# A change to a kernel

A Trainium2 kernel in raw Bass. Each change is traced through the code before it is run; then its result is given, and at the end why.

## The inputs

From the reference program:

~~~python
D_MODEL = 1024
BATCH = 1
SEQ = 256
DEPTH = 2
N_A_LAYERS = DEPTH // 2
N_B_LAYERS = DEPTH - N_A_LAYERS
RMS_EPS = 1e-6
RET_HEADS = D_MODEL // 256
RET_QK_DIM = D_MODEL // RET_HEADS
RET_V_DIM = 2 * D_MODEL // RET_HEADS
RET_IN_WIDTH = 6 * D_MODEL
RET_CHUNK = 128
RET_ROT_BASE = 10000.0
GN_EPS = 1e-6
ATT_HEADS = 16
ATT_HEAD_DIM = D_MODEL // ATT_HEADS
DIL_GROUPS = ((128, 1), (512, 4), (2048, 16))
N_GROUPS = 3
ATT_BLOCK = 128
ROPE_THETA = 500000.0
ROPE_DIMS = ATT_HEAD_DIM // 4
Q_WIDTH = N_GROUPS * ATT_HEADS * ATT_HEAD_DIM
D_FF = 2816
CONV_WIDTH = 3
MEM_LEN = 256
EPS = 1e-6
GLA_HEADS = 4
GLA_DV = 96
GLA_DK = 48
GLA_QK = GLA_HEADS * GLA_DK
GLA_WIDTH = GLA_HEADS * GLA_DV
GLA_GATE_RANK = 16
GLA_TAU = 16.0
GLA_CHUNK = 64
CONV_WIDTH_2 = 256
CONV_K = 3
MLA_HEADS = 6
MLA_NOPE = 64
MLA_ROPE = 32
MLA_V = 64
MLA_Q_RANK = 256
MLA_KV_RANK = 256
MLA_WIDTH = MLA_HEADS * MLA_V
ROPE_BASE = 10000.0
Q_BLOCK = 128
D_MIX = GLA_WIDTH + CONV_WIDTH_2 + MLA_WIDTH
def setup_inputs(seed=0):
    out = dict(first_inputs(seed))
    for name, value in second_inputs(seed + 1).items():
        if name != "x":
            out[name + "_2"] = value
    return out
def setup_inputs(seed=0):
    import zlib
    import numpy as np
    out = dict(_drawn_inputs(seed))
    spreads = {}
    factors = {'kv_norm': 3.264,
     'norm_ffn_post': 2.89,
     'ffn_conv_b': 2.833,
     'norm_mix_2': 4.492,
     'gla_b_gate_2': 44.078,
     'gla_norm_2': 64.0,
     'mla_q_norm_2': 8.0,
     'mla_kv_norm_2': 8.0,
     'norm_xattn_2': 29.041,
     'norm_mem_2': 27.652,
     'norm_final_2': 7.945}
    for name, (base, spread) in spreads.items():
        noise = np.random.default_rng([zlib.crc32(name.encode()), seed]).standard_normal(out[name].shape)
        drawn = base * np.exp(spread * noise) if base else spread * noise
        out[name] = __import__('jax').numpy.asarray(drawn.astype(out[name].dtype))
    for name, factor in factors.items():
        out[name] = (out[name] * factor).astype(out[name].dtype)
    return out
~~~

## The kernel

This version passes the check below. Parts that the changes do not touch are left out, as marked.

~~~python
from contextlib import ExitStack
import numpy as np
import concourse.bass as bass
from concourse import mybir
ALU = mybir.AluOpType
ACT = mybir.ActivationFunctionType
F32 = mybir.dt.float32
F32R = mybir.dt.float32r
I32 = mybir.dt.int32
AX_X = mybir.AxisListType.X
P = 128
SEQ = 256
NT = SEQ // P
D = 1024
KD = D // P
DEPTH = 2
RET_HEADS, RET_QK, RET_V = 4, 256, 512
RET_KT = RET_HEADS * RET_V // P
ATT_HEADS, ATT_HD, GROUPS = 16, 64, ((128, 1), (512, 4), (2048, 16))
# ... lines 20 to 41 left out
MQK = NOPE + MROPE
# ... lines 43 to 47 left out
EPS = 1e-6
# ... lines 49 to 52 left out
CUT = np.cumsum((0,) + SPLITS)
CW = 2048
# ... lines 55 to 59 left out
def weight_blocks():
# ... lines 61 to 89 left out
    part = lambda *ps: np.concatenate([r(CUT[p], CUT[p + 1]) for p in ps])
# ... lines 91 to 110 left out
        step = 2 if kind == "out" else KD if len(cols) * KD <= CW else 4
# ... lines 112 to 116 left out
COLS = {}
# ... lines 118 to 159 left out
    after = (same & (tok[:, None] > tok[None, :])).astype(f)
# ... lines 161 to 163 left out
def hybrid_stack(nc, x_in, x_cols_in, wstream, cols_d, rows_in, gate_in, mem_in, mem_cols_in, pos_in, ident_d, ret_in, dil_in, sec_in, out):
    chunks, starts, _ = chunk_plan()
# ... lines 166 to 168 left out
    with ctx:
        def sb(name, shape, dt=F32):
            return ctx.enter_context(nc.sbuf_tensor(name, shape, dt))
        def sem(name):
            return ctx.enter_context(nc.semaphore(name))
# ... lines 174 to 177 left out
        xn = sb("xn", [P, NT, D])
# ... lines 179 to 184 left out
        gain_row = sb("gain_row", [P, D])
# ... lines 186 to 193 left out
        sq_sum, rstd, var_eps, half = stat[:, 0:8], stat[:, 8:16], stat[:, 16:24], stat[:, 24:32]
# ... lines 195 to 202 left out
        x_sq, x_rstd, ph_rstd = stat[:, 78:80], stat[:, 80:82], stat[:, 82:84]
# ... lines 204 to 208 left out
        pair = ctx.enter_context(nc.psum_tensor("pair", [P, 2, 2, 512], F32))
# ... lines 210 to 231 left out
        x_cols = first_cols[:, DEPTH * KD:].rearrange("p (k s) -> p k s", k=KD)
        FIRST_X = (0, DEPTH * KD + KD // 2 * SEQ, DEPTH * KD + KD * SEQ)
# ... lines 234 to 269 left out
        ocat = xn[:, :, 0:GV]
        m_oT = [xn[:, a // 2, GV + a % 2 * SEQ:GV + (a % 2 + 1) * SEQ] for a in range(MLA_PAIRS)]
        causal = tables[:, 0:384]
        upto, after = tables[:, 384:512], tables[:, 512:640]
# ... lines 274 to 276 left out
        mem_rows = cut(4096, NT, D)
# ... lines 278 to 281 left out
        e_v = gain_row[:, :].rearrange("p (t c) -> p t c", t=NT)
# ... lines 283 to 294 left out
        half_summed = sem("half_summed")
# ... lines 296 to 303 left out
        hi_ready, lo_ready, chunk_used = sem("hi_ready"), sem("lo_ready"), sem("chunk_used")
        half_used, half_low = sem("half_used"), sem("half_low")
        drained_a = [sem(f"drained_by_act{i}") for i in range(2)]
        drained_v = [sem(f"drained_by_dve{i}") for i in range(2)]
        turned, turned_hi, turned_lo = sem("turned"), sem("turned_hi"), sem("turned_lo")
        ssq_ready, var_ready, rstd_ready = sem("ssq_ready"), sem("var_ready"), sem("rstd_ready")
        x_ssq, x_rstd_ready = sem("x_ssq"), sem("x_rstd_ready")
        rstd_spread, spread_out, phases_out = sem("rstd_spread"), sem("spread_out"), sem("phases_out")
        x_half, gv_ready = sem("x_half"), sem("gv_ready")
        row_hi, row_lo = sem("row_hi"), sem("row_lo")
        rstd_step = sem("rstd_step")
        x_ready, post_ready = sem("x_ready"), sem("post_ready")
        dve_step, act_step = sem("dve_step"), sem("act_step")
# ... lines 317 to 331 left out
        pool_init = sem("pool_init")
        gla_pe, gla_act, gla_dve = sem("gla_pe"), sem("gla_act"), sem("gla_dve")
        conv_act, conv_pool, conv_hi = sem("conv_act"), sem("conv_pool"), sem("conv_hi")
        mem_hi, mem_lo = sem("mem_hi"), sem("mem_lo")
        keys_half = sem("keys_half")
        q_hi, q_lo = sem("q_hi"), sem("q_lo")
        o_split = sem("o_split")
        conv_lo, gate_ready = sem("conv_lo"), sem("gate_ready")
        stored = sem("stored")
        gained, scaled = sem("gained"), sem("scaled")
        class Walk:
            def __init__(self):
                self.chunk = self.block = 0
                self.n = {}
                self.by = [{"a": 0, "v": 0}, {"a": 0, "v": 0}]
            def up(self, what, k=1):
                self.n[what] = self.n.get(what, 0) + k
                return self.n[what]
            def at(self, what):
                return self.n.get(what, 0)
            def next_block(self, reader):
                p = self.block % 2
                before = dict(self.by[p])
                self.block += 1
                self.by[p][reader] += 1
                return p, self.by[p][reader], before
# ... lines 358 to 363 left out
        post_scratch = cut(10000, NT, D)
# ... lines 365 to 378 left out
        def _(sp):
            n = 0
            for c, cuts in enumerate(FIRST_LOADS):
                src = wstream[starts[c]:starts[c] + P * width[c]].rearrange("(p n) -> p n", p=P)
                for i, (a, b) in enumerate(zip(cuts, cuts[1:])):
                    if i == 0 and c < 2:
                        sp.dma_start(first_cols[:, FIRST_X[c]:FIRST_X[c + 1]], x_cols_in[:, FIRST_X[c]:FIRST_X[c + 1]]).then_inc(x_cols_sem[c], 16)
                    sp.dma_start(raw[:, c, a:b], src[:, a:b]).then_inc(w_landed[c] if b == CW else part_in[n], 16)
                    n += b < CW
            def load(c, ahead=0, offset=0):
                if c >= RAW:
                    sp.wait_ge(lo_ready, ahead + (c - RAW + 1))
                src = wstream[bass.ds(offset + starts[c], P * width[c])].rearrange("(p n) -> p n", p=P)
                sp.dma_start(raw[:, c % RAW, 0:width[c]], src).then_inc(w_landed[c % RAW], 16)
            decays = RET_HEADS * SEQ
            sp.dma_start(tables[:, decays:decays + 2 * SEQ], ret_in[:, decays:]).then_inc(turning_in, 16)
            load(RAW)
            for t in range(NT):
                sp.dma_start(x[:, t, :], x_in[t * P:(t + 1) * P, :]).then_inc(x_in_sem[t], 16)
            load(RAW + 1)
            sp.dma_start(tables[:, 0:decays], ret_in[:, 0:decays]).then_inc(ret_tables_in, 16)
            sp.dma_start(ident[:, :], ident_d).then_inc(ident_in, 16)
            load(RAW + 2)
            sp.dma_start(cols[:, :], cols_d).then_inc(cols_in_sem, 16)
            sp.dma_start(wgate[:, :], gate_in).then_inc(small_in, 16)
            sp.dma_start(posi[:, :], pos_in).then_inc(small_in, 16)
            c = RAW + 3
            while c < NCH:
                same = next((n for n in range(c, NCH) if width[n] != width[c]), NCH) - c
                rounds = same // RAW if c >= RAW else 0
                if rounds >= 2:
                    with sp.Fori(0, rounds) as i:
                        for m in range(RAW):
                            load(c + m, i * RAW, i * (RAW * P * width[c]))
                    c += rounds * RAW
# ... lines 414 to 423 stand in the diff
            w = Walk()
            pool.memset(xn[:, 0, 0:P], 1.0).then_inc(seeded, 1)
            pool.memset(half, -0.5).then_inc(pool_init, 1)
            pool.memset(ones, 1.0).then_inc(pool_init, 1)
            pool.memset(g_lr[0:GLA_RANK + 1, :], 1.0).then_inc(pool_init, 1)
            pool.wait_ge(pool_init, 3)
            def inverse_root(out, n, signal, key):
                pool.wait_ge(rstd_step, w.up("step"))
                pool.tensor_tensor(out, var_eps[:, 0:n], half[:, 0:n], ALU.pow).then_inc(signal, 1)
                pool.wait_ge(signal, w.up(key))
            def rsqrt(done, count, sums, out, scale, signal=rstd_ready, key="rstd", eps=EPS):
                n = sums.shape[1]
                pool.wait_ge(done, count)
                pool.tensor_scalar(var_eps[:, 0:n], sums, scale, eps, ALU.mult, ALU.add).then_inc(rstd_step, 1)
                inverse_root(out, n, signal, key)
            def x_rsqrt():
                for t in range(NT):
                    rsqrt(x_ssq, w.up("x_ssq"), x_sq[:, t:t + 1], x_rstd[:, t:t + 1], 1.0 / D, x_rstd_ready, "x_rstd")
            def raw_rsqrt(eps):
                for t in range(NT):
                    pool.wait_ge(x_ssq, w.up("x_ssq"))
                    pool.tensor_scalar(x_var[:, t:t + 1], x_sq[:, t:t + 1], 1.0 / D, EPS, ALU.mult, ALU.add).then_inc(rstd_step, 1)
                    pool.wait_ge(rstd_step, w.up("step"))
                    pool.tensor_tensor(x_rstd[:, t:t + 1], x_var[:, t:t + 1], half[:, 0:1], ALU.pow).then_inc(x_rstd_ready, 1)
                    w.up("x_rstd")
                pool.tensor_scalar(ffn_eps, x_var, eps, None, ALU.mult).then_inc(ffn_eps_ready, 1)
                pool.wait_ge(ffn_eps_ready, w.up("ffn_eps"))
            def post_rsqrt(eps=(D * EPS, D * EPS)):
                for t in range(NT):
                    pool.wait_ge(ssq_ready, w.up("ssq", 2))
                    pool.tensor_scalar(var_eps[:, 0:1], sq_sum[:, 2 * t:2 * t + 1], sq_sum[:, 2 * t + 1:2 * t + 2], eps[t],
                                       ALU.add, ALU.add).then_inc(rstd_step, 1)
                    inverse_root(rstd[:, t:t + 1], 1, rstd_ready, "rstd")
            raw_eps = (ffn_eps[:, 0:1], ffn_eps[:, 1:2])
            def scale_gates(l, first, last):
                for i in range(first, last):
                    pool.wait_ge(gv_ready, l * (FF_TILES - 1) + i)
                    pool.tensor_tensor(f_gate[i % 2], f_u[i % 2][:, 0, :], rstd_row[:, :], ALU.mult).then_inc(gate_scaled, 1)
            def load_gain(row):
                pool.dma_start(gain_row[:, :], rows_in[row].partition_broadcast(P)).then_inc(gain_in, 16)
# ... lines 464 to 468 left out
            def group_rsqrt():
                pool.wait_ge(var_ready, w.up("var"))
                pool.tensor_tensor(var_eps[:, 0:NT], sq_sum[:, 0:NT], ffn_eps, ALU.add).then_inc(rstd_step, 1)
                inverse_root(rstd[:, 0:NT], NT, rstd_ready, "rstd")
            raw_rsqrt(EPS)
# ... lines 474 to 479 left out
            pool.wait_ge(x_ready, w.up("x", NT))
            load_gain(1)
            pool.dma_start(mem_t[1], mem_cols_in).then_inc(mem_in_sem, 16)
            raw_rsqrt(D * EPS)
# ... lines 484 to 487 left out
            pool.wait_ge(x_ready, w.up("x", NT))
# ... lines 489 to 492 left out
            pool.wait_ge(x_ready, w.up("x", NT))
            load_gain(3)
            raw_rsqrt(D * EPS)
# ... lines 496 to 500 left out
            rsqrt(mem_ssq, NT, mem_sq, mem_rstd, 1.0 / D, mem_rstd_ready, "mem_rstd")
            scale_gates(1, 6, 2 * ROPE_AT + 3)
            pool.wait_ge(rope_sin, 2)
            for h in range(MLA_H):
                scale_gates(1, 2 * ROPE_AT + 3 + h, 2 * ROPE_AT + 4 + h)
                for s in (slice(0, MROPE // 2), slice(MROPE // 2, MROPE)):
# ... lines 507 to 510 left out
            for l in range(DEPTH):
                x_rsqrt()
                rsqrt(ssq_ready, w.up("ssq", 2 * NT), sq_sum[:, 0:2 * NT], rstd[:, 0:2 * NT], 1.0 / RANK)
                rsqrt(var_ready, w.up("var"), sq_sum[:, 0:NT * GLA_H], rstd[:, 0:NT * GLA_H], 1.0 / GLA_DV)
# ... lines 515 to 518 left out
                for f in range(2):
                    pool.tensor_scalar(c_o[:, f, :], c_u[:, f, :], cols[:, cw + f * 3 + 2:cw + f * 3 + 3], None, ALU.mult).then_inc(conv_pool, 1)
                    for i, sh in ((1, 1), (0, 2)):
# ... lines 522 to 525 left out
                        pool.tensor_tensor(c_o[:, f, sh:SEQ], c_o[:, f, sh:SEQ], c_tap[:, 0:SEQ - sh], ALU.add).then_inc(conv_pool, 1)
# ... lines 527 to 531 left out
                pool.tensor_tensor(c_o, c_o, c_g, ALU.mult).then_inc(conv_pool, 1)
                w.up("conv")
                if l + 1 < DEPTH:
                    pool.wait_ge(pair_out, (l + 1) * MLA_PAIRS)
                    pool.dma_start(mem_t[l + 4], mem_cols_in).then_inc(mem_in_sem, 16)
                norm_keys(l)
                x_rsqrt()
# ... lines 539 to 545 stand in the diff
            def product(out_ap, lhi, llo, rhi, rlo, first, last):
                pe.matmul(out_ap, lhi, rhi, start=first, stop=False, skip_group_check=True)
                pe.matmul(out_ap, lhi, rlo, start=False, stop=False, skip_group_check=True)
                return pe.matmul(out_ap, llo, rhi, start=False, stop=last, skip_group_check=True)
            def begin_block(reader):
                p, _, before = w.next_block(reader)
                if before["a"]:
                    pe.wait_ge(drained_a[p], before["a"])
                if before["v"]:
                    pe.wait_ge(drained_v[p], before["v"])
# ... lines 556 to 558 left out
            def tokens(reader, hi, lo, k0=0, lhs_ready=None, between=(), tile=in_order, part=None, rows_apart=False):
# ... lines 560 to 562 left out
                first, last = (0, wd) if part is None else (part * wd // 2, (part + 1) * wd // 2)
# ... lines 564 to 566 left out
                while k < left:
# ... lines 568 to 573 left out
                    if rows_apart and k == 0:
                        order = [("high", 0)] + [i for s in range(1, len(ks)) for i in (("high", s), ("low", s - 1))] + [("low", len(ks) - 1)]
                        for which, s in order:
                            sl = slice(s * wd, (s + 1) * wd)
# ... lines 578 to 586 left out
                            if (which, s) == order[-1]:
                                mm.then_inc(chunk_used, 1)
# ... lines 589 to 593 left out
                    for s in range(len(ks)):
                        if c < len(FIRST_PARTS) and s * wd in FIRST_PARTS[c]:
                            pe.wait_ge(part_lo, part_count(c, s * wd))
                        if lhs_ready is not None and s % 2 == 0:
                            lhs_ready(k, k + 2)
                        sl = slice(s * wd + first, s * wd + last)
                        for t in range(NT):
                            mm = product(pair[:, p, t, 0:last - first], tile(hi[:, k0 + k, :], t), tile(lo[:, k0 + k, :], t),
                                         whi[:, slot, sl], wlo[:, slot, sl], k == 0, k == left - 1)
                        k += 1
                        if s == len(ks) - 1:
                            mm.then_inc(half_used if part == 0 else chunk_used, 1)
                        if s % 2 and between:
                            between.pop(0)()
                    w.chunk += part != 0
            def features(reader, hi, lo, k0=0, lhs_ready=None, between=()):
                p = begin_block(reader)
                between = list(between)
                for k in range(0, KD, 4):
# ... lines 613 to 616 left out
                    for s in range(4):
# ... lines 618 to 632 left out
                        if lhs_ready is not None and s % 2 == 0:
                            lhs_ready(k + s, k + s + 2)
                        for f in range(4):
                            sl = slice(s * 512 + f * P, s * 512 + (f + 1) * P)
# ... lines 637 to 640 left out
                        if s == 3:
                            mm.then_inc(chunk_used, 1)
# ... lines 643 to 645 left out
            def up_tile(held=None, between=(), merged=True, acts=(ahl, ahl), rows=None):
# ... lines 647 to 649 left out
                if held is not None:
# ... lines 651 to 654 left out
                if held is not None or rows is not None:
# ... lines 656 to 670 left out
                    mm.then_inc(chunk_used, 1)
# ... lines 672 to 678 left out
                for k in range(KD):
# ... lines 680 to 686 left out
                    if k == KD - 1:
                        mm.then_inc(chunk_used, 1)
# ... lines 689 to 691 left out
            def to_model(hi, lo, tiles, first, last, into=None, between=(), tile_ready=None, second_free=None):
# ... lines 693 to 705 left out
                for i, (s, nb, t) in enumerate(todo):
# ... lines 707 to 716 left out
                    if last and s == len(tiles) - 1 and i < len(todo) - 1:
                        mm.then_inc(half_summed, 1)
                    if i == len(todo) - 1:
                        mm.then_inc(chunk_used, 1)
# ... lines 721 to 724 left out
            def summed_in_pairs(second_free=None):
                into, sums_read[:] = [], []
                for t in range(NT):
                    if t and second_free is not None:
                        p, _, earlier = w.next_block("v")
                        second_free += [(reader[p], earlier[by]) for reader, by in ((drained_a, "a"), (drained_v, "v")) if earlier[by]]
# ... lines 731 to 733 left out
                    sums_read.append((drained_v[p], w.by[p]["v"]))
# ... lines 735 to 743 left out
            def added(t, k):
                if t and k in (0, 2, 4):
                    pe.wait_ge(x_half, w.up("x_half"))
                elif k == 0 or t and k == 6:
                    pe.wait_ge(x_ready, w.up("x"))
            def summed(t, k):
                if t and k == 0:
                    pe.wait_ge(x_half, w.up("x_half"))
                elif k == 0 or t and k == KD // 2:
                    pe.wait_ge(*sums_read[t])
            def seam_keys(seam, *cuts):
# ... lines 755 to 758 left out
                def some(first, last):
                    for k in range(first, last):
# ... lines 761 to 768 left out
                        elif k == KD - 1:
                            mm.then_inc(chunk_used, 1)
# ... lines 771 to 812 left out
            def spread_rows():
                pe.wait_ge(x_rstd_ready, w.up("x_rstd", NT))
# ... lines 815 to 818 left out
            def spread_phases():
                pe.wait_ge(q_lo, 4)
                pe.wait_ge(x_rstd_ready, w.up("x_rstd", NT))
# ... lines 822 to 1001 left out
            quarters = ((0, 0), (0, 1), (1, 0), (1, 1))
# ... lines 1003 to 1020 left out
            def drained(reader):
                p = (w.block - 1) % 2
                return ({"a": drained_a, "v": drained_v}[reader][p], w.by[p][reader])
# ... lines 1024 to 1262 left out
        def _(act):
# ... lines 1264 to 1301 left out
            def post_squares(in_pairs=False):
                first, last = (pair[:, w.next_block("v")[0], :, :] if in_pairs else bank[:, 2 * t:2 * t + 2, :] for t in range(NT))
                scratch = post_scratch[:, :, :].rearrange("p t (n c) -> p t n c", n=2)
                w.chunk += 1
                for t, sums in enumerate((first, last)):
                    for nb in range(2):
                        if t and nb:
                            act.wait_ge(chunk_used, w.chunk)
                        else:
                            act.wait_ge(half_summed, w.up("half"))
                        i = 2 * t + nb
                        act.activation(scratch[:, t, nb, :], sums[:, nb, :], ACT.Square, accum_out=sq_sum[:, i:i + 1]).then_inc(ssq_ready, 1)
# ... lines 1314 to 1325 left out
            def rows_out(dst, gain, each=False, classes=False, keys=None):
                for g in range(KD // 2):
                    if keys is not None and g == 0:
                        act.wait_ge(keys_half, keys + 1)
                    elif keys is not None and g == KD // 4:
                        act.wait_ge(chunk_used, w.chunk + 1)
# ... lines 1332 to 1346 left out
            def x_scale_ready():
                act.wait_ge(x_rstd_ready, w.up("x_rstd", NT))
# ... lines 1349 to 1382 left out
            def ret_cross():
# ... lines 1384 to 1387 left out
                summed_crosses.append((drained_v[p], n))
# ... lines 1389 to 1422 left out
            def ffn(l):
# ... lines 1424 to 1432 left out
                for i in range(FF_TILES):
# ... lines 1434 to 1441 left out
                    elif i < FF_TILES - 1:
                        at = fc + i * 4
                        act.wait_ge(gate_scaled, w.up("gate"))
                        act.activation(f_conv[i % 2], f_gate[i % 2], ACT.Identity,
                                       bias=cols[:, at + 3:at + 4], scale=cols[:, at + 2:at + 3]).then_inc(conv_base, 1)
# ... lines 1447 to 1467 left out
                    if i == FF_TILES - 1:
                        act.wait_ge(drained_v[p], n)
# ... lines 1470 to 1481 left out
            for k in range(KD):
                if k % 2 == 0:
                    act.wait_ge(turned_lo, w.at("turn") - KD // 2 + k // 2 + 1)
                ins = act.activation(in_place(ahi[:, k, :]), by_class(bank[:, k // 2, (k % 2) * SEQ:(k % 2 + 1) * SEQ]), ACT.Copy,
                               scale=cols[:, COLS["norm_mix_pre"] + KD + k:COLS["norm_mix_pre"] + KD + k + 1])
# ... lines 1487 to 1492 left out
            def dil_exp(b, h):
# ... lines 1494 to 1496 left out
                for qt, sl in enumerate((slice(0, DIL_W), slice(DIL_W, 2 * DIL_W))):
                    act.activation(d_p[n % 2][:, sl], d_p[n % 2][:, sl], ACT.Exp, bias=shift[:, qt:qt + 1],
                                   scale=ATT_HD ** -0.5, accum_out=total[:, qt:qt + 1]).then_inc(exp_done, 1)
# ... lines 1500 to 1503 left out
            def read_values(v):
                p, n, _ = w.next_block("a")
                low, high = slice(0, CLS), slice(CLS, P)
                for t in range(NT):
                    act.activation(v[low, t, 0:2 * P], pair[low, p, t, 0:2 * P], ACT.Copy, scale=ph_rstd[low, t:t + 1]).then_inc(act_step, 1)
                    act.activation(v[high, t, :].rearrange("p (a d) -> p a d", a=3)[:, 0:3:2, :],
                                   pair[high, p, t, 0:2 * P].rearrange("p (a d) -> p a d", a=2), ACT.Copy,
                                   scale=ph_rstd[high, t:t + 1]).then_inc(act_step, 1)
                    act.activation(v[high, t, P:2 * P], pair[low, p, t, 2 * P:3 * P], ACT.Copy, scale=ph_rstd[low, t:t + 1]).then_inc(act_step, 1)
# ... lines 1513 to 1570 left out
            def summed(t):
# ... lines 1572 to 1574 left out
                act.wait_ge(drained_v[p], n)
            for l in range(DEPTH):
# ... lines 1577 to 1598 left out
                for s in range(2):
                    for t in range(NT):
                        i = s * NT + t
                        sl = slice(s * RANK, (s + 1) * RANK)
                        act.activation(m_cn[:, t, sl], pair[:, p, t, sl], ACT.Square, scale=x_rstd[:, t:t + 1], accum_out=sq_sum[:, i:i + 1]).then_inc(ssq_ready, 1)
# ... lines 1604 to 1618 left out
                for u in range(2):
# ... lines 1620 to 1624 left out
                    if u == 0:
                        act.wait_ge(gla_dve, 14 * l + 1)
                        act.activation(g_e, g_e, ACT.Exp, scale=-1.0).then_inc(gla_act, 1)
# ... lines 1628 to 1644 left out
                act.activation(g_E1, b0, ACT.Exp, scale=1.0 / GLA_TAU).then_inc(act_step, 1)
                act.activation(g_E2, b0, ACT.Exp, scale=-1.0 / GLA_TAU).then_inc(act_step, 1)
                act.activation(g_E3, b1, ACT.Exp, scale=1.0 / GLA_TAU).then_inc(gla_act, 1)
                both = slice(0, GLA_HALF + GLA_DK)
                act.activation(dec[:, 0:GLA_PAIRS], bank[both, 3, 0:GLA_PAIRS], ACT.Exp, scale=1.0 / GLA_TAU).then_inc(act_step, 1)
                act.activation(dec[:, GLA_PAIRS:], bank[both, 2, 0:GLA_PAIRS], ACT.Exp, scale=1.0 / GLA_TAU).then_inc(gla_act, 1)
# ... lines 1651 to 1657 left out
                for t in range(NT):
                    act.activation(m_kr[:, t, :], pair[:, p, t, 0:MROPE], ACT.Copy, scale=x_rstd[:, t:t + 1]).then_inc(act_step, 1)
# ... lines 1660 to 1665 left out
                def mla(g):
# ... lines 1667 to 1673 left out
                    if 0 <= g - 1 < MLA_H:
                        h = g - 1
                        act.wait_ge(max_ready, mla_at(l) + h + 1)
                        for qt, sl in enumerate((slice(0, P), slice(P, 384))):
                            act.activation(m_p[h % 2][:, sl], m_p[h % 2][:, sl], ACT.Exp, bias=nmx[:, qt:qt + 1],
                                           scale=MQK ** -0.5, accum_out=den[:, qt:qt + 1]).then_inc(exp_done, 1)
# ... lines 1680 to 1686 left out
                def mix_out(g):
                    tiles, gains = mix_tiles[g]
                    act.wait_ge(turned, w.up("turn"))
                    for i in range(len(tiles)):
                        ins = act.activation(bhi[:, tiles[i], :], bank[:, g, i * SEQ:(i + 1) * SEQ], ACT.Copy,
                                             scale=1.0 if gains[i] is None else cols[:, gains[i]:gains[i] + 1])
# ... lines 1693 to 1697 left out
                read_block(m_sgg, GV, ACT.Silu, scale=x_rstd)
# ... lines 1699 to 1723 left out
                act.wait_ge(drained_v[p], n)
# ... lines 1725 to 1734 left out
                for t in range(NT):
                    ins = act.activation(e_v[:, t, 0:2 * MEM_HD], pair[:, p, t, 0:2 * MEM_HD], ACT.Copy, scale=mem_rstd[:, t:t + 1])
                ins.then_inc(drained_a[p], 1)
                catch_up()
                def q_cross(half):
                    p, _, _ = w.next_block("v")
                    act.activation(e_cross[half], pair[:, p, :, SEQ:2 * SEQ], ACT.Copy).then_inc(cross_out, 1)
                w.up("x_rstd", NT)
# ... lines 1743 to 1745 left out
                def mem_exp(h):
# ... lines 1747 to 1750 left out
                    for t in range(NT):
                        act.activation(e_p[h % 2][:, t, :], bank[:, h % 2, t * MEM_LEN:(t + 1) * MEM_LEN], ACT.Exp,
                                       bias=nmx[:, t:t + 1], scale=q_scale[:, t:t + 1], accum_out=den[:, t:t + 1]).then_inc(exp_done, 1)
# ... lines 1754 to 1774 left out
                for t in range(NT):
                    ins = act.activation(e_v[:, t, 2 * MEM_HD:], pair[:, p, t, 0:2 * MEM_HD], ACT.Copy, scale=mem_rstd[:, t:t + 1])
# ... lines 1777 to 1780 left out
                catch_up()
                mem_head(3)
                if l + 1 < DEPTH:
                    for g in range(KD // 2):
                        mem_high(l + 4, g)
                passed()
# ... lines 1787 to 1800 stand in the diff
            w = Walk()
            split = [len(FIRST_PARTS)]
            def split_lo(c):
                while split[0] <= min(c + RING, NCH - 1):
                    n = split[0]
                    dve.wait_ge(hi_ready, n + 1)
                    dve.tensor_tensor(wlo[:, n % RING, 0:width[n]], raw[:, n % RAW, 0:width[n]],
                                      whi[:, n % RING, 0:width[n]].bitcast(F32), ALU.subtract).then_inc(lo_ready, 1)
                    split[0] += 1
            def split_half(last):
                n = split[0]
                part = slice(CW // 2 * last, CW // 2 * (last + 1))
                assert width[n] == CW
                dve.wait_ge(hi_ready, n + 1)
                dve.tensor_tensor(wlo[:, n % RING, part], raw[:, n % RAW, part],
                                  whi[:, n % RING, part].bitcast(F32), ALU.subtract).then_inc(lo_ready if last else half_low, 1)
                split[0] += last
            def used(k):
# ... lines 1819 to 1821 left out
                dve.wait_ge(chunk_used, w.chunk)
            def passed():
                w.chunk += 1
                dve.wait_ge(chunk_used, w.chunk)
# ... lines 1826 to 1830 left out
            def low_half(lo, src, hi, gcol, classes=False):
                if classes:
                    lo, src, hi = in_place(lo), by_class(src), in_place(hi)
                if gcol is None:
                    return dve.tensor_tensor(lo, src, hi.bitcast(F32), ALU.subtract)
                return dve.scalar_tensor_tensor(lo, src, cols[:, gcol:gcol + 1], hi.bitcast(F32), ALU.mult, ALU.subtract)
            def turn_out(dst, tiles, gain, src, each=False, classes=False):
                dve.wait_ge(turned_hi, w.up("turn"))
                for i, k in enumerate(tiles):
                    for (hi, lo, k0), gcol in zip(dst, gain):
                        ins = low_half(lo[:, k0 + k, :], src[:, i * SEQ:(i + 1) * SEQ], hi[:, k0 + k, :],
                                       None if gcol is None else gcol + k, classes)
# ... lines 1843 to 1848 left out
            def add_post(in_pairs=False):
                w.chunk += 1
                w.up("half", 3)
                gains = gain_row[:, :].rearrange("p (n c) -> p n c", n=2)
                xg = xn[:, :, :].rearrange("p t (n c) -> p t n c", n=2)
                sums, done = [], []
                for t in range(NT):
                    if in_pairs:
                        p, n, _ = w.next_block("v")
                        sums.append(pair[:, p, :, :])
                        done.append((drained_v[p], n))
# ... lines 1860 to 1866 left out
                def weigh(t, nb):
                    dve.wait_ge(ssq_ready, w.up("ssq"))
                    ins = dve.scalar_tensor_tensor(xg[:, t, nb, :], sums[t][:, nb, :], float(D) ** 0.5, gains[:, nb, :], ALU.mult, ALU.mult)
# ... lines 1870 to 1878 left out
                dve.scalar_tensor_tensor(x[:, 0, :], xn[:, 0, :], rstd[:, 0:1], x[:, 0, :], ALU.mult, ALU.add).then_inc(x_ready, 1)
                if in_pairs:
                    weigh(1, 0)
                weigh(1, 1)
                dve.wait_ge(post_ready, half_done[1])
                dve.wait_ge(rstd_ready, w.up("rstd"))
                for i in range(4):
                    if i == 2:
                        dve.wait_ge(*done[1])
# ... lines 1888 to 1894 stand in the diff
                dve.tensor_tensor(xh[:, 0, :, :], xh[:, 0, :, :], pair[:, p, :, :], ALU.add).then_inc(drained_v[p], 1)
# ... lines 1896 to 1910 stand in the diff
                for k in (2 * g, 2 * g + 1):
                    ins = low_half(lo[:, k0 + k, :], mem_t[n][:, k, :], hi[:, k0 + k, :], COLS["norm_mem_2"] + n // 4 * KD + k)
                ins.then_inc(mem_lo, 1)
            def first_lo(c, i):
                a, b = FIRST_PARTS[c][i:i + 2]
                n = part_count(c, a)
                dve.wait_ge(part_hi, n)
                dve.tensor_tensor(wlo[:, c, a:b], raw[:, c, a:b], whi[:, c, a:b].bitcast(F32), ALU.subtract).then_inc(part_lo, 1)
                if b == CW:
                    dve.wait_ge(part_lo, n)
                    dve.tensor_copy(warm_v, half[:, 0:1]).then_inc(lo_ready, 1)
# ... lines 1922 to 1939 left out
            def rotate(h):
# ... lines 1941 to 1943 left out
                for b in range(2):
# ... lines 1945 to 1947 left out
                    ins.then_inc(dve_step if b == 0 else drained_v[p], 1)
                dve.wait_ge(dve_step, w.up("step", 3))
                dve.wait_ge(drained_v[p], n)
                o = r_qk[h % 2]
                dve.tensor_tensor(o[:, :, 0:SEQ], r_c[:, :, 0:SEQ], r_s[:, :, SEQ:512], ALU.subtract).then_inc(rotated, 1)
                dve.tensor_tensor(o[:, :, SEQ:512], r_c[:, :, SEQ:512], r_s[:, :, 0:SEQ], ALU.add).then_inc(rotated, 1)
            def rotate_part(h, b):
                p, n, _ = w.next_block("v")
                dve.wait_ge(cross_out, w.up("cross"))
                dve.tensor_tensor(r_u, pair[:, p, :, 0:SEQ], r_cross, ALU.add).then_inc(drained_v[p], 1)
                if b == 0 and h >= 2:
                    dve.wait_ge(scored, h - 1)
                dve.wait_ge(drained_v[p], n)
# ... lines 1961 to 1966 left out
                dve.tensor_tensor(o[:, SEQ:512], r_c[:, b, SEQ:512], r_s[:, b, 0:SEQ], ALU.add).then_inc(rotated if b else dve_step, 1)
                if b == 0:
                    w.up("step", 2)
            def ret_decay(h):
# ... lines 1971 to 1973 left out
                else:
                    dve.wait_ge(ret_tables_in, 16)
                    dve.wait_ge(x_rstd_ready, NT)
                for kt, (at, n) in enumerate(((0, SEQ), (SEQ, P))):
                    dve.scalar_tensor_tensor(r_sc[:, at:at + n], bank[:, 0, at:at + n], x_rstd[:, kt:kt + 1], decay[:, h, 0:n],
                                             ALU.mult, ALU.mult).then_inc(masked, 1)
            def ret_norm(h, g_at):
# ... lines 1981 to 1987 left out
                dve.tensor_copy(sq_sum[:, 0:NT], mv[:, :, 1]).then_inc(var_ready, 1)
# ... lines 1989 to 2042 left out
            def rope_angles():
# ... lines 2044 to 2060 left out
                dve.tensor_scalar(tmp16, tmp16, -1.0, float(np.pi / 2), ALU.mult, ALU.add).then_inc(rope_ready, 1)
            def ffn(l):
# ... lines 2063 to 2070 left out
                for i in range(FF_TILES):
# ... lines 2072 to 2076 left out
                    if i < FF_TILES - 1:
                        dve.wait_ge(cross_out, w.up("cross"))
                        dve.tensor_tensor(f_u[i % 2], pair[:, p, :, 0:SEQ], f_cross[i % 2], ALU.add).then_inc(drained_v[p], 1)
# ... lines 2080 to 2086 left out
                    else:
                        if i == 0:
                            dve.wait_ge(spread_out, w.up("spread"))
                            dve.wait_ge(drained_v[p], n)
# ... lines 2091 to 2093 left out
                    dve.scalar_tensor_tensor(cv[:, 2:SEQ], gate[:, 0:SEQ - 2], cols[:, at:at + 1], cv[:, 2:SEQ], ALU.mult, ALU.add).then_inc(conv_done, 1)
                    if i:
                        gv_low(i - 1)
                    if i == FF_TILES - 1:
                        dve.wait_ge(gelu_done, w.up("ff"))
                        dve.tensor_tensor(gv, gl, pair[:, p, 1, 0:SEQ], ALU.mult).then_inc(drained_v[p], 1)
                    if l and i == 7:
                        rope_angles()
                    if l and i == 2 * MEM_AT + 1:
                        p, n, _ = w.next_block("v")
                        dve.wait_ge(mem_spread, 1)
                        dve.tensor_copy(mem_row, pair[:, p, 0, 0:SEQ]).then_inc(drained_v[p], 1)
                        dve.wait_ge(drained_v[p], n)
                        dve.tensor_copy(warm_v, half[:, 0:1]).then_inc(mem_row_ready, 1)
# ... lines 2108 to 2128 left out
            def dil_sum():
                p, n, _ = w.next_block("v")
                dve.wait_ge(cross_out, w.up("cross"))
                dve.tensor_tensor(d_u, pair[:, p, :, 0:SEQ], d_cross[p], ALU.add).then_inc(drained_v[p], 1)
                drawn[:] = [drained_v[p], n]
            def dil_rope(b, j):
# ... lines 2135 to 2141 left out
                dve.tensor_tensor(tiles, tiles, d_sway, ALU.add).then_inc(qk_out, 1)
            top, top_neg = mx, nmx
            def softmax_max(src, mask, dst, parts, scale, n, prior, own=None):
# ... lines 2145 to 2150 left out
                for more, qt, s, m in parts:
                    if more and qt == 0:
                        dve.wait_ge(dve_step, w.at("step"))
                    dve.tensor_tensor_reduce(dst[:, m], src[:, s], mask[:, m], 1.0, mx[:, qt:qt + 1] if more else -3.0e38,
                                             ALU.add, ALU.max, mx[:, qt:qt + 1]).then_inc(dve_step, 1)
                    w.up("step")
                dve.wait_ge(dve_step, w.at("step"))
                dve.tensor_scalar(nmx, mx, -scale, None, ALU.mult).then_inc(max_ready, 1)
# ... lines 2159 to 2247 left out
            for l in range(DEPTH):
# ... lines 2249 to 2266 left out
                ins.then_inc(drained_v[p], 1)
# ... lines 2268 to 2282 left out
                dve.scalar_tensor_tensor(g_e.rearrange("p t d -> p (t d)"), g_la.rearrange("p t d -> p (t d)"), -2.0,
                                         bank[:, 3, 0:2 * GQK], ALU.mult, ALU.add).then_inc(gla_dve, 1)
# ... lines 2285 to 2295 left out
                for t in range(NT):
                    ins = dve.tensor_copy(m_v[:, t, 3 * MV:6 * MV].rearrange("p (h d) -> p h d", h=3), kv[:, t, :, NOPE:P])
                    ins.then_inc(drained_v[p] if t == NT - 1 else dve_step, 1)
# ... lines 2299 to 2310 left out
                for t in range(NT):
# ... lines 2312 to 2318 left out
                    dve.tensor_tensor(qr[:, :, h2:], qc[:, :, h2:], qs[:, :, 0:h2], ALU.add).then_inc(roped, 1)
# ... lines 2320 to 2337 left out
                dve.tensor_tensor(m_kr[:, :, h2:], kc[:, :, h2:], ks[:, :, 0:h2], ALU.add).then_inc(dve_step, 1)
# ... lines 2339 to 2405 left out
                for g in range(2, 10, 2):
# ... lines 2407 to 2418 left out
                    if g == 4:
                        p, n, _ = w.next_block("v")
                        dve.wait_ge(conv_act, l + 1)
                        dve.tensor_tensor(c_u, c_c, pair[:, p, :, SEQ:2 * SEQ], ALU.mult).then_inc(drained_v[p], 1)
# ... lines 2423 to 2427 left out
                dve.tensor_tensor(c_bg.rearrange("p f (h s) -> p (f h) s", h=2), pair[:, p, :, :].rearrange("p f (h s) -> p (f h) s", h=2),
                                  rstd_row[:, :].unsqueeze(1).to_broadcast([P, 4, SEQ]), ALU.mult).then_inc(drained_v[p], 1)
# ... lines 2430 to 2441 left out
                add_product()
# ... lines 2443 to 2448 left out
                def q_sum(half):
                    p, _, _ = w.next_block("v")
                    dve.wait_ge(cross_out, w.up("cross"))
                    dve.tensor_tensor(e_qT[:, 2 * half:2 * half + 2, :], pair[:, p, :, 0:SEQ], e_cross[half], ALU.add).then_inc(drained_v[p], 1)
# ... lines 2453 to 2461 left out
                dve.wait_ge(x_rstd_ready, NT * (6 + 2 * l))
                dve.tensor_scalar(q_scale, x_rstd, MEM_HD ** -0.5, None, ALU.mult).then_inc(dve_step, 1)
                w.up("step")
                step(dve.tensor_scalar(q_nscale, x_rstd, -(MEM_HD ** -0.5), None, ALU.mult))
                def mem_weigh(h, then=None):
# ... lines 2467 to 2470 left out
                    if then is not None:
# ... lines 2472 to 2489 left out
                passed()
                w.next_block("a")
                mem_head(2)
                catch_up()
                mem_head(3)
                if l + 1 < DEPTH:
# ... lines 2496 to 2510 stand in the diff
    a = {k: np.ascontiguousarray(v) for k, v in inputs.items()}
    a["att_w"] = np.concatenate([a["att_w_kv"], a["att_w_q"][0]], axis=1)
    chunks, starts, total = chunk_plan()
    stream = np.empty(total, np.float32)
    for (name, layer, cs, ks), at in zip(chunks, starts):
        m = a[name] if layer is None else a[name][layer]
# ... lines 2517 to 2520 left out
    ff = ff.reshape(DEPTH, FF_TILES, P, 4).transpose(2, 0, 1, 3).reshape(P, -1)
    cw = a["conv_w_2"].reshape(DEPTH, 3, 2, P).transpose(3, 0, 2, 1).reshape(P, -1)
    gla = np.broadcast_to(a["gla_norm_2"][:, None, :], (DEPTH, GLA_H, GLA_DV))
# ... lines 2524 to 2538 left out
    args.append(nc.dram_tensor("out_d", (SEQ, D), F32, kind="ExternalOutput").ap())
# ... lines 2540 to 2542 left out
~~~

## The check

Each version is built for the chip and then run in the instruction-level simulator with its race detector on. The run must end, and the outputs must be finite and agree with the reference within bounds. A version can fail by a data race, a semaphore race, a deadlock, NaN or inf, wrong values, a read of memory that it has not written, or a refusal by the build. The simulator fills memory that was never written with NaN and refuses most reads of bytes that still belong to an earlier tile.

## Change 1, to the kernel above

~~~diff
--- before.py
+++ after.py
@@ -414,10 +414,10 @@
                 else:
                     load(c)
                     c += 1
-            for t in range(NT):
-                sp.wait_ge(x_ready, NT * 4 + t + 1)
-                first = D // 2 if t else 0
-                sp.dma_start(out[t * P:(t + 1) * P, first:D], xn[:, t, first:D]).then_inc(stored, 16)
+            sp.wait_ge(scaled, 1)
+            sp.dma_start(out[0:P, :], xn[:, 0, :]).then_inc(stored, 16)
+            sp.wait_ge(x_ready, NT * 4 + 1)
+            sp.dma_start(out[P:2 * P, D // 2:D], xn[:, 1, D // 2:D]).then_inc(stored, 16)
             sp.wait_ge(stored, 16 * (NT + 1))
         @block.gpsimd
         def _(pool):
@@ -539,7 +539,8 @@
             pool.wait_ge(mixed, mix_base(DEPTH - 1) + MEM_H)
             load_gain(4)
             rsqrt(x_ssq, w.up("x_ssq"), x_sq[:, 0:1], x_rstd[:, 0:1], 1.0, x_rstd_ready, "x_rstd")
-            inverse_root(x_rstd[:, 1:2], 1, x_rstd_ready, "x_rstd")
+            pool.wait_ge(rstd_step, w.up("step"))
+            pool.tensor_tensor(x_rstd[:, 1:2], var_eps[:, 1:2], half[:, 0:1], ALU.pow).then_inc(x_rstd_ready, 1)
         @block.tensor
         def _(pe):
             w = Walk()
@@ -1787,14 +1788,16 @@
                 catch_up()
             summed(0)
             act.activation(post_scratch[:, 0, :], x[:, 0, :], ACT.Square, scale=D ** -0.5, accum_out=x_sq[:, 0:1]).then_inc(x_ssq, 1)
-            act.wait_ge(x_half, 4 * 3 + 2 * DEPTH)
+            act.wait_ge(x_half, 4 * 3 + 2 * DEPTH + 1)
             act.activation(post_scratch[:, 1, 0:D // 2], x[:, 1, 0:D // 2], ACT.Square, scale=D ** -0.5, accum_out=sq_sum[:, 0:1]).then_inc(x_ssq, 1)
             summed(1)
             act.activation(post_scratch[:, 1, D // 2:D], x[:, 1, D // 2:D], ACT.Square, scale=D ** -0.5, accum_out=sq_sum[:, 1:2]).then_inc(x_ssq, 1)
-            act.wait_ge(gained, 1)
-            act.wait_ge(x_rstd_ready, w.up("x_rstd", NT))
+            act.wait_ge(gained, 3)
+            act.wait_ge(x_rstd_ready, w.up("x_rstd"))
+            act.activation(xn[:, 0, :], xn[:, 0, :], ACT.Copy, scale=x_rstd[:, 0:1]).then_inc(scaled, 1)
+            act.wait_ge(x_rstd_ready, w.up("x_rstd"))
             act.activation(xn[:, 1, 0:D // 2], xn[:, 1, 0:D // 2], ACT.Copy, scale=x_rstd[:, 1:2]).then_inc(scaled, 1)
-            act.wait_ge(scaled, 1)
+            act.wait_ge(scaled, 2)
             act.dma_start(out[P:2 * P, 0:D // 2], xn[:, 1, 0:D // 2]).then_inc(stored, 16)
         @block.vector
         def _(dve):
@@ -1888,7 +1891,7 @@
                     sl = slice(i * D // 4, (i + 1) * D // 4)
                     ins = dve.scalar_tensor_tensor(x[:, 1, sl], xn[:, 1, sl], rstd[:, 1:2], x[:, 1, sl], ALU.mult, ALU.add)
                     ins.then_inc(x_ready if i == 3 else x_half, 1)
-            def add_product(meanwhile=None):
+            def add_product():
                 xh = x[:, :, :].rearrange("p t (n c) -> p t n c", n=2)
                 p, n, _ = w.next_block("v")
                 dve.wait_ge(half_summed, w.up("half", 2))
@@ -1896,15 +1899,27 @@
                 p, n, _ = w.next_block("v")
                 dve.wait_ge(half_summed, w.up("half"))
                 dve.tensor_tensor(xh[:, 1, 0, :], xh[:, 1, 0, :], pair[:, p, 0, :], ALU.add).then_inc(x_half, 1)
-                if meanwhile is not None:
-                    meanwhile()
                 w.chunk += 1
                 dve.wait_ge(chunk_used, w.chunk)
                 dve.tensor_tensor(xh[:, 1, 1, :], xh[:, 1, 1, :], pair[:, p, 1, :], ALU.add).then_inc(drained_v[p], 1)
-            def final_gain():
+            def add_last():
+                quarters = [(t, slice(i * D // 2, (i + 1) * D // 2)) for t in range(NT) for i in range(2)]
                 dve.wait_ge(gain_in, 16 * w.up("gain"))
-                dve.wait_ge(x_half, 4 * 3 + 2 * DEPTH)
-                dve.tensor_tensor(xn[:, 1, 0:D // 2], x[:, 1, 0:D // 2], gain_row[:, 0:D // 2], ALU.mult).then_inc(gained, 1)
+                w.chunk += 1
+                for i, (t, part) in enumerate(quarters):
+                    if i % 2 == 0:
+                        p, n, _ = w.next_block("v")
+                    if i < 3:
+                        dve.wait_ge(half_summed, w.up("half"))
+                    else:
+                        dve.wait_ge(chunk_used, w.chunk)
+                    ins = dve.tensor_tensor(x[:, t, part], x[:, t, part], pair[:, p, i % 2, :], ALU.add)
+                    ins.then_inc(drained_v[p] if i % 2 else x_half, 1)
+                    if i % 2:
+                        dve.wait_ge(drained_v[p], n)
+                    else:
+                        dve.wait_ge(x_half, 4 * 3 + 2 * DEPTH + t)
+                    dve.tensor_tensor(xn[:, t, part], x[:, t, part], gain_row[:, part], ALU.mult).then_inc(gained, 1)
             def mem_low(n, g):
                 hi, lo, k0 = mem_rows_of[n]
                 dve.wait_ge(mem_hi, w.up("mem"))
@@ -2496,15 +2511,15 @@
                     for g in range(KD // 2):
                         mem_low(l + 4, g)
                 passed()
-                add_product(final_gain if l == DEPTH - 1 else None)
-            first, second = slice(0, D // 2), slice(D // 2, D)
-            dve.wait_ge(x_rstd_ready, NT * (4 + 2 * DEPTH) + 1)
-            dve.scalar_tensor_tensor(xn[:, 0, first], x[:, 0, first], x_rstd[:, 0:1], gain_row[:, first], ALU.mult, ALU.mult).then_inc(dve_step, 1)
+                if l + 1 < DEPTH:
+                    add_product()
+                else:
+                    add_last()
             dve.wait_ge(x_ssq, NT * (4 + 2 * DEPTH) + 3)
-            dve.tensor_scalar(var_eps[:, 0:1], sq_sum[:, 0:1], sq_sum[:, 1:2], EPS, ALU.add, ALU.add).then_inc(rstd_step, 1)
-            dve.scalar_tensor_tensor(xn[:, 0, second], x[:, 0, second], x_rstd[:, 0:1], gain_row[:, second], ALU.mult, ALU.mult).then_inc(x_ready, 1)
+            dve.tensor_scalar(var_eps[:, 1:2], sq_sum[:, 0:1], sq_sum[:, 1:2], EPS, ALU.add, ALU.add).then_inc(rstd_step, 1)
+            dve.wait_ge(gained, 4)
             dve.wait_ge(x_rstd_ready, NT * (4 + 2 * DEPTH) + 2)
-            dve.scalar_tensor_tensor(xn[:, 1, second], x[:, 1, second], x_rstd[:, 1:2], gain_row[:, second], ALU.mult, ALU.mult).then_inc(x_ready, 1)
+            dve.tensor_scalar(xn[:, 1, D // 2:D], xn[:, 1, D // 2:D], x_rstd[:, 1:2], None, ALU.mult).then_inc(x_ready, 1)
 def kernel(**inputs):
     import concourse.bacc as bacc
     from concourse.bass_utils import run_bass_kernel_spmd as run
~~~

### Trace

1. The diff, hunk by hunk.
 - SP: row tile 0 is stored in one DMA after `scaled` 1, and the right half of row tile 1 after `x_ready` 9. The `stored` total stays 48.
 - Pool tail: `inverse_root(x_rstd[:, 1:2], ...)`, which read `var_eps[:, 0:1]`, becomes a `rstd_step` wait and a pow on `var_eps[:, 1:2]`.
 - ACT tail: `x_half` target +1, `gained` 1 to 3, a new in-place scale of `xn[:, 0, :]`, and `scaled` 1 to 2.
 - DVE: `add_product` loses `meanwhile`, and `add_last` replaces `final_gain`, working on four quarters of `x`, `xn` and `pair`.
 - DVE tail: the wait `x_rstd_ready >= NT * (4 + 2 * DEPTH) + 1` and both writes of `xn[:, 0]` go. The variance goes to `var_eps[:, 1:2]`, and a `gained` 4 wait is added.

2. Stores. Three DMAs add 16 each to `stored`: two from SP and one from ACT. The last wait is 16 * 3 = 48. `x_ready` stands at 8 after four posts of two each, so the single DVE increment at the end makes 9, which equals `NT * 4 + 1`. SP's first store waits for `scaled` 1, raised by ACT's scale of all of `xn[:, 0, :]`. The counts close.

3. `x_half`. Each post raises it three times, giving 12. `add_product` now runs three times, reaching 15. In `add_last`, i=0 makes 16 and i=2 makes 17. The self-wait is `4 * 3 + 2 * DEPTH + t`: 16 for t=0 and 17 for t=1. ACT waits for 17 before squaring `x[:, 1, 0:D // 2]`, the half that i=2 writes. Exact.

4. Blocks in `add_last`. i=0 calls `next_block`, i=1 raises `drained_v[p]`; i=2 calls it again, i=3 raises it. The former `add_product` also took two "v" blocks with one raise each, so PE's begin counts and ACT's `summed(t)` counts stand. `half_summed` is consumed once for i=0, 1, 2, total 3 as before, and i=3 waits for `chunk_used`. The order of PE's `todo` is left out; `post_squares` consumes the same signals as (0,0), (0,1), (1,0), and the printed `quarters` agrees.

5. PSUM banks. `pair[:, p, i % 2, :]` is 512 fp32 values, 2 KiB, one bank. Is PE writing a bank that DVE reads? At i=0 DVE reads bank nb=0 of slot p while PE moves to nb=1, a different bank. The Trainium skill page on PSUM states that collisions arise per bank and quadrant, so neighbouring quarters are safe in the signalled order.

6. DVE's same-engine dependency. The multiply by `gain_row` reads `x[:, t, part]`, written by the instruction before it. For i even the wait is `x_half` 16 or 17; for i odd it is `drained_v[p]` at n. Each read has a completion wait.

7. `xn` and `gain_row`. `gain_in` is awaited before the first quarter; its DMA hangs on `mixed`, raised before the last chunk of PE's last projection, so no cycle appears. Now `xn[:, 0]` is written from the first quarter on. The printed aliases `ocat` and `m_oT` belong to the mixer, whose projection ended before the memory part. Whether a memory buffer lies in `xn` is in left-out lines.

8. ACT tail. `gained` rises once per quarter, and 3 covers (0,0), (0,1), (1,0): all of `xn[:, 0, :]` and the left half of row 1. The fourth multiply touches the right half only. The `x_rstd` walk advances by 1 twice instead of `NT` once, so each scale waits for its own column. `scaled` 2 follows the second scale. `x_rstd[:, 0:1]` as a per-partition scale is a legal operand.

9. DVE tail data. `gained` 4 precedes the read of `xn[:, 1, D // 2:D]`, and `x_rstd_ready` +2 precedes the read of `x_rstd[:, 1:2]`. `sq_sum[:, 0:2]` is complete at `x_ssq` 16 + 3 = 19. The column `var_eps[:, 1:2]` differs from Pool's `var_eps[:, 0:1]`, so this write does not land on the column that Pool is still reading.

10. `rstd_step` at the end. Let the count before the tail be N. Pool's `rsqrt` waits for `x_ssq` 17, issues `pool.tensor_scalar(var_eps[:, 0:1], ...).then_inc(rstd_step, 1)`, then in `inverse_root` waits with `pool.wait_ge(rstd_step, w.up("step"))` for N+1. DVE issues `dve.tensor_scalar(var_eps[:, 1:2], ...).then_inc(rstd_step, 1)`, and Pool then waits for N+2. Could DVE's increment be the one that makes N+1?

11. Orders in front of DVE's increment. Its own queue holds waits on `gain_in`, `half_summed`, `chunk_used`, `x_half`, `drained_v` and then `x_ssq` 19. `x_ssq` 18 and 19 come from ACT squares that wait for `x_half` 17 and `summed(1)`. In the tail ACT's first printed wait on `x_rstd_ready` comes after those squares. Pool's contribution to this chain is the `gain_in` DMA, which is issued before the `rsqrt`. Nothing says that Pool's `tensor_scalar` has completed when DVE's runs.

12. The removed block carried exactly that order. Earlier, `dve.wait_ge(x_rstd_ready, NT * (4 + 2 * DEPTH) + 1)` stood before DVE's `tensor_scalar`. That value is raised by Pool's first pow, which comes after Pool's N+1 wait, so DVE could only supply N+2. With the wait gone, a delayed Pool lets DVE raise N to N+1, and the N+1 wait passes before Pool's own `tensor_scalar` has landed. The pow then reads `var_eps[:, 0:1]` with no effective guard. The overview page of the Trainium skill says that engines run in parallel and synchronise only through semaphores, so later x_ssq values are no substitute for that order.

13. Timing usually favours Pool, since two ACT squares separate `x_ssq` 17 from 19, so values would probably come out right. The missing order is nevertheless present on every schedule, and an ordering detector sees it without a bad interleaving. The later N+2 wait needs both increments and is unambiguous.

14. Weighing. The counts, banks and `xn` reads close on printed lines, apart from left-out aliases. What remains is `rstd_step`: two engines increment it with no order between them, and the first wait can be met by either. The separate column `var_eps[:, 1:2]` prevents the overwrite but leaves the shared semaphore. The forecast is a semaphore race on `rstd_step`, with the exposed read of `var_eps[:, 0:1]` as its consequence.

Verdict before the run: it fails with a semaphore race (chance of passing: 7 in 100).

### Result

The version failed with a semaphore race.

~~~text
SemaphoreRace: DVE (I-12976) increments semaphore 153:rstd_step from 34 to 35 and is not ordered after Pool (I-758)'s wait for it >= 34, which can be met by Pool (I-756) (incremented it to 34) and also by this update: on hardware the wait may pass after either.
~~~

## Trying a fix

Step 12 found it: N+1 is 34, Pool I-758 is the wait, Pool I-756 its own increment, and DVE I-12976 the unordered one to 35. Restoring DVE's deleted wait on `x_rstd_ready` supplies the order; only that removed line is at fault.

~~~diff
--- before.py
+++ after.py
@@ -2516,4 +2516,5 @@
                 else:
                     add_last()
+            dve.wait_ge(x_rstd_ready, NT * (4 + 2 * DEPTH) + 1)
             dve.wait_ge(x_ssq, NT * (4 + 2 * DEPTH) + 3)
             dve.tensor_scalar(var_eps[:, 1:2], sq_sum[:, 0:1], sq_sum[:, 1:2], EPS, ALU.add, ALU.add).then_inc(rstd_step, 1)
~~~

`x_rstd_ready` 17 is raised by Pool's first pow, which follows the wait for 34, so DVE's increment becomes ordered after that wait. Pool needs only ACT's square of row 0 to reach it, and that needs nothing after the new wait, so no cycle arises. The residual risk is an earlier user of `xn[:, 0, :]` in left-out lines, now overwritten sooner, which the first message may have hidden. Chance of passing: 88 in 100.

The patched version passed the check.

The run confirms that DVE's restored wait closes the race and that nothing else fails; the patched version was not run on a chip. The patch cures the fault and keeps `add_last`. It gives up letting DVE's last variance run beside Pool's first pow, which Pool's second pow follows anyway. The forecast's "Pool needs only ACT's square of row 0" is false: `pool.wait_ge(mixed, mix_base(DEPTH - 1) + MEM_H)` also stands before it.

## Why change 1 failed

An update that could also meet another engine's wait must be ordered after that wait, or after the increments that the wait counted. The message states the first form. Before the change, DVE's wait on Pool's first pow gave that order. On a chip the harm is unsettled: an early pass lifts the completion guard on `var_eps[:, 0:1]`, yet each Q7 core serves the same partitions of both Pool instructions in turn.

The trace in hindsight. Step 12 decided it: it tied the removed wait to Pool's N+1 wait and showed that DVE could supply N+1. The message gives N = 33. Recounted: `x_half` 12 + 3 = 15, then 16 and 17; `x_ssq` 16 + 3 = 19; `stored` 3 * 16 = 48; `x_ready` 8 + 1 = 9.

Steps 4 and 5 relied on left-out lines for the order of `todo`, and step 7 left the aliases of `xn` open. The patched version keeps `add_last` and its accesses unchanged and passes, so the check accepts both. The unguarded read of `var_eps[:, 0:1]` that step 12 describes was not observed to give a wrong value.

To carry over. When a change drops a wait on one engine, list every semaphore which that engine increments afterwards and shares with another incrementer. Check that each such update still comes after every earlier wait of the other engine that it could also meet, or after the increments which that wait counted.
